# A change to a kernel

A Trainium2 kernel in Tile. Each change is traced through the code before it is run; then its result is given, and at the end why.

## The reference

~~~python
import jax, jax.numpy as jnp
from jax import lax
import numpy as np
D_MODEL = 1024
BATCH = 1
SEQ = 512
DEPTH = 2
N_MIXERS = 2
FOURIER_GROUPS = 4
FOURIER_GROUP_DIM = D_MODEL // FOURIER_GROUPS
RET_HEADS = 4
RET_QK_DIM = D_MODEL // RET_HEADS
RET_V_DIM = 2 * RET_QK_DIM
RET_CHUNK = 128
ROPE_BASE = 10000.0
D_FF = -(-8 * D_MODEL // (3 * 256)) * 256
EPS = 1e-6
kernel_name = "hybrid_fourier_retention_adaln_encoder"
def rmsnorm(x, g):
    xf = x.astype(jnp.float32)
    y = xf * lax.rsqrt(jnp.mean(xf * xf, axis=-1, keepdims=True) + EPS)
    return (y * g.astype(jnp.float32)).astype(x.dtype)
def modulate(h, shift, scale):
    return h * (1.0 + scale[:, None, :]) + shift[:, None, :]
def fourier_mixer(h, w_o):
    B, S, D = h.shape
    hg = h.astype(jnp.float32).reshape(B, S, FOURIER_GROUPS, FOURIER_GROUP_DIM)
    f = jnp.fft.fftn(hg, axes=(1, 3), norm="ortho").real.astype(h.dtype)
    return f.reshape(B, S, D) @ w_o
def rotary(x, pos):
    half = x.shape[-1] // 2
    inv_freq = ROPE_BASE ** (-jnp.arange(half, dtype=jnp.float32) / half)
    ang = pos[:, None] * inv_freq[None, :]
    cos, sin = jnp.cos(ang), jnp.sin(ang)
    x1, x2 = x[..., :half], x[..., half:]
    return jnp.concatenate([x1 * cos - x2 * sin, x1 * sin + x2 * cos], axis=-1)
def chunk_retention(q, k, v, log_gamma, inclusive):
    B, H, S, dk = q.shape
    dv = v.shape[-1]
    C = RET_CHUNK
    N = S // C
    to_chunks = lambda a: jnp.moveaxis(a.reshape(B, H, N, C, a.shape[-1]), 2, 0)
    qc, kc, vc = to_chunks(q), to_chunks(k), to_chunks(v)
    t = jnp.arange(C)
    diff = t[:, None] - t[None, :]
    mask = (diff >= 0) if inclusive else (diff > 0)
    lg = log_gamma.astype(jnp.float32)[:, None, None]
    dmask = jnp.where(mask, jnp.exp(jnp.where(mask, diff, 0).astype(jnp.float32) * lg), 0.0)
    tf = t.astype(jnp.float32)[None, :, None]
    q_decay = jnp.exp((tf + 1.0) * lg)
    k_decay = jnp.exp((C - 1.0 - tf) * lg)
    chunk_decay = jnp.exp(C * lg)
    def step(R, xs):
        qb, kb, vb = xs
        scores = jnp.einsum('bhtd,bhsd->bhts', qb, kb) * dmask
        inner = jnp.einsum('bhts,bhsv->bhtv', scores, vb)
        cross = jnp.einsum('bhtd,bhdv->bhtv', qb, R) * q_decay
        R = R * chunk_decay + jnp.einsum('bhsd,bhsv->bhdv', kb * k_decay, vb)
        return R, inner + cross
    R0 = jnp.zeros((B, H, dk, dv), jnp.float32)
    _, out = lax.scan(step, R0, (qc, kc, vc))
    return jnp.moveaxis(out, 0, 2).reshape(B, H, S, dv)
def retention_mixer(h, w_in, w_out, log_g_fwd, log_g_bwd):
    B, S, _ = h.shape
    H, dk, dv = RET_HEADS, RET_QK_DIM, RET_V_DIM
    proj = h @ w_in
    q, k, v, g = jnp.split(proj, [H * dk, 2 * H * dk, 2 * H * dk + H * dv], axis=-1)
    heads = lambda a, d: a.astype(jnp.float32).reshape(B, S, H, d).transpose(0, 2, 1, 3)
    pos = jnp.arange(S, dtype=jnp.float32)
    q = rotary(heads(q, dk), pos)
    k = rotary(heads(k, dk), pos) * (dk ** -0.5)
    v = heads(v, dv)
    y_fwd = chunk_retention(q, k, v, log_g_fwd, True)
    flip = lambda a: jnp.flip(a, axis=2)
    y_bwd = flip(chunk_retention(flip(q), flip(k), flip(v), log_g_bwd, False))
    y = y_fwd + y_bwd
    mu = jnp.mean(y, axis=-1, keepdims=True)
    var = jnp.mean(jnp.square(y - mu), axis=-1, keepdims=True)
    y = (y - mu) * lax.rsqrt(var + EPS)
    y = y.transpose(0, 2, 1, 3).reshape(B, S, H * dv).astype(h.dtype)
    return (jax.nn.silu(g) * y) @ w_out
def swiglu(h, w_in, w_out):
    gate, up = jnp.split(h @ w_in, 2, axis=-1)
    return (jax.nn.silu(gate) * up) @ w_out
def setup_inputs(seed: int = 0) -> dict:
    key = jax.random.key(seed)
    ks = jax.random.split(key, 14)
    D, F = D_MODEL, D_FF
    n_four = len(range(0, DEPTH, N_MIXERS))
    n_ret = len(range(1, DEPTH, N_MIXERS))
    ret_in_w = 2 * RET_HEADS * RET_QK_DIM + 2 * RET_HEADS * RET_V_DIM
    ret_v_w = RET_HEADS * RET_V_DIM
    nrm = lambda k, shape, s: jax.random.normal(k, shape, jnp.float32) * s
    return {
        "x": nrm(ks[0], (BATCH, SEQ, D), 1.0),
        "c": nrm(ks[1], (BATCH, D), 1.0),
        "w_ada": nrm(ks[2], (DEPTH, D, 6 * D), 0.5 * D ** -0.5),
        "b_ada": nrm(ks[3], (DEPTH, 6 * D), 0.01),
        "norm_mix_g": 1.0 + nrm(ks[4], (DEPTH, D), 0.02),
        "norm_ffn_g": 1.0 + nrm(ks[5], (DEPTH, D), 0.02),
        "w_fourier_out": nrm(ks[6], (n_four, D, D), D ** -0.5),
        "w_ret_in": nrm(ks[7], (n_ret, D, ret_in_w), D ** -0.5),
        "w_ret_out": nrm(ks[8], (n_ret, ret_v_w, D), ret_v_w ** -0.5),
        "w_ffn_in": nrm(ks[9], (DEPTH, D, 2 * F), D ** -0.5),
        "w_ffn_out": nrm(ks[10], (DEPTH, F, D), F ** -0.5),
        "final_norm_g": 1.0 + nrm(ks[11], (D,), 0.02),
        "w_ada_final": nrm(ks[12], (D, 2 * D), 0.5 * D ** -0.5),
        "b_ada_final": nrm(ks[13], (2 * D,), 0.01),
    }
def reference(x, c, w_ada, b_ada, norm_mix_g, norm_ffn_g, w_fourier_out, w_ret_in, w_ret_out,
              w_ffn_in, w_ffn_out, final_norm_g, w_ada_final, b_ada_final):
    hidx = jnp.arange(RET_HEADS, dtype=jnp.float32)
    log_g_fwd = jnp.log1p(-jnp.exp2(-5.0 - hidx))
    log_g_bwd = jnp.flip(log_g_fwd)
    c_act = jax.nn.silu(c)
    for i in range(DEPTH):
        mod = c_act @ w_ada[i] + b_ada[i]
        sh1, sc1, g1, sh2, sc2, g2 = jnp.split(mod, 6, axis=-1)
        h = modulate(rmsnorm(x, norm_mix_g[i]), sh1, sc1)
        j = i // N_MIXERS
        if i % N_MIXERS == 0:
            m = fourier_mixer(h, w_fourier_out[j])
        else:
            m = retention_mixer(h, w_ret_in[j], w_ret_out[j], log_g_fwd, log_g_bwd)
        x = x + g1[:, None, :] * m
        h = modulate(rmsnorm(x, norm_ffn_g[i]), sh2, sc2)
        x = x + g2[:, None, :] * swiglu(h, w_ffn_in[i], w_ffn_out[i])
    shf, scf = jnp.split(c_act @ w_ada_final + b_ada_final, 2, axis=-1)
    return modulate(rmsnorm(x, final_norm_g), shf, scf)
_drawn_inputs = setup_inputs
def setup_inputs(seed=0):
    import zlib
    import numpy as np
    out = dict(_drawn_inputs(seed))
    spreads = {}
    factors = {'b_ada': 3.445,
     'norm_mix_g': 6.683,
     'norm_ffn_g': 6.915,
     'final_norm_g': 2.977,
     'b_ada_final': 4.284}
    for name, (base, spread) in spreads.items():
        noise = np.random.default_rng([zlib.crc32(name.encode()), seed]).standard_normal(out[name].shape)
        drawn = base * np.exp(spread * noise) if base else spread * noise
        out[name] = __import__('jax').numpy.asarray(drawn.astype(out[name].dtype))
    for name, factor in factors.items():
        out[name] = (out[name] * factor).astype(out[name].dtype)
    return out
~~~

## The kernel

This version passes the check below. Parts that the changes do not touch are left out, as marked.

~~~python
import math
from contextlib import ExitStack
import numpy as np
import concourse.bass as bass
import concourse.tile as tile
from concourse import mybir
from concourse._compat import with_exitstack
from concourse.masks import make_identity
F32 = mybir.dt.float32
F32R = mybir.dt.float32r
I32 = mybir.dt.int32
AF = mybir.ActivationFunctionType
ALU = mybir.AluOpType
P = 128
D = 1024
S = 512
DEPTH = 2
H = 4
DK = 256
DV = 512
FF = 2816
EPS = 1e-6
NT = S // P
ND = D // P
UNITS = FF // 256
FFN_SUPER = [(0, 3), (3, 2), (5, 2), (7, 2), (9, 2)]
FFN_AFTER = {3: [0], 5: [1], 7: [2], 10: [3, 4]}
# ... lines 28 to 35 stand in the diff
        plan[name] = (w, layer, k0, nk, c0, nc)
    for n in range(2):
        for kp in range(4):
            put(("wo", n, kp), "w_fourier_out", 0, 2 * kp, 2, 512 * n, 512)
    for i in range(DEPTH):
# ... lines 41 to 46 left out
        for ch in range(6):
            for q in range(ND):
                put(("ada", i, ch, q), "w_ada", i, None, None, 1024 * ch + P * q, P)
    for ch in range(2):
# ... lines 51 to 62 left out
def _packed(inputs):
    parts, where = {}, {}
    for name, (w, layer, k0, nk, c0, nc) in _plan().items():
        src = inputs[w] if layer is None else inputs[w][layer]
# ... lines 67 to 74 left out
def _tables():
# ... lines 76 to 81 left out
    scale = 1.0 / math.sqrt(S * g)
    ch = np.concatenate([np.cos(ang) * scale, np.sin(ang) * scale], axis=1)
    half = DK // 2
# ... lines 85 to 87 left out
    rot = np.concatenate([np.cos(a), np.sin(a)], axis=1)
# ... lines 89 to 104 left out
def trunk(ctx, tc, A, where, out):
    nc = tc.nc
    pool = lambda name, bufs, **kw: ctx.enter_context(tc.tile_pool(name=name, bufs=bufs, **kw))
    const = pool("const", 1)
# ... lines 109 to 116 left out
    small = pool("small", 2)
    psum = pool("psum", 8, space=bass.MemoryType.PSUM)
    RS = -8192.0
    def ps():
        return psum.tile([P, 512], F32, name="ps")
    def t2k():
        return tmp.tile([P, 512], F32, name="t2k")
    def t4k(dtype=F32):
        return big.tile([P, D], dtype, name="t4k")
    def held(tag, dtype=F32R):
        return hpool.tile([P, D], dtype, name=tag)
    def tok(m):
        return slice(m * P, (m + 1) * P)
    def half(n):
        return slice(n * 512, (n + 1) * 512)
    def f32(ap):
        return ap.bitcast(F32)
    def k2(t):
        return t.rearrange("p (k c) -> p k c", k=2)
    def k4(t):
        return t.rearrange("p (k c) -> p k c", k=4)
    def split(dst_h, dst_l, src, low=None):
        nc.scalar.copy(out=dst_h, in_=src)
        (low or nc.vector).tensor_tensor(out=dst_l, in0=src, in1=f32(dst_h), op=ALU.subtract)
    def mm3(o, a, b, first, last, **kw):
        (ah, al), (bh, bl) = a, b
# ... lines 143 to 175 stand in the diff
    nc.scalar.activation(out=warm, in_=warm, func=AF.Silu)
    make_identity(nc, ident)
    program = []
    def add(fn, *needs):
        program.append((needs, fn))
    steps, at, fresh = [], {}, []
    state = {"step": 0, "load": 0, "piece": 0}
    loads, ready, mods, low_on, opening, wide = {}, {}, {}, {}, set(), set()
    def pieces_of(step):
        if step[0] == "ada" or len(step) != 5:
            return [step]
        kind, i, u, tag, _ = step
        if (kind, i, u) in opening:
# ... lines 189 to 203 left out
    def high_low(raw, on=None):
        h = highs.tile([P, D], F32R, name="high")
        low = lows.tile([P, D], F32R, name="low")
        split(h, low, raw, on)
        return h, low
    def use_next():
# ... lines 210 to 220 left out
        else:
            h, low = (k2(t) for t in high_low(loads.pop(step), on=low_on.get(step)))
            ready[step] = [(h[:, k, :], low[:, k, :]) for k in range(2)]
    def combined(step):
        kind, i, u, tag, _ = step
        r = lambda k, s: loads[kind, i, u, k, s]
        def minus(dst, p, q, eng=nc.gpsimd):
# ... lines 228 to 239 left out
        elif tag == "6":
            t2 = comb.tile([P, D], F32, name="t2")
# ... lines 242 to 249 left out
    def settle(key):
        last = at["ada", *key, ND - 1]
        while state["step"] <= last:
            use_next()
    def run():
        for needs, fn in program:
            if needs:
                upto = max(at[n] for n in needs) + 1 + LOOK
                while state["step"] < min(upto, len(steps)):
                    use_next()
            fn(*[ready.pop(n) for n in needs])
    def conditioning(step, t):
        _, i, ch, q = step
        n = i * 6 + ch
        if q == 0:
            mods[i, ch] = const.tile([P, ND], F32, name=f"mod{n}")
        v = mods[i, ch]
        nc.vector.scalar_tensor_tensor(
            out=t, in0=t, scalar=1.0, in1=c_act, op0=ALU.mult, op1=ALU.mult, accum_out=v[:, q : q + 1]
        )
# ... lines 270 to 473 stand in the diff
                for k in range(2):
# ... lines 475 to 480 stand in the diff
                for i in range(2):
                    g, s = (j + i) // 2, hs + i * P
                    for k in range(2):
                        nc.tensor.matmul(
                            o[:, i * hs : (i + 1) * hs], ch[:, k, s : s + P], a[g][:, k, hs:S], start=k == 0, stop=k == 1
                        )
                nc.scalar.copy(out=sq[j // 4][:, j % 4 : j % 4 + 2, :], in_=o.rearrange("p (j t) -> p j t", t=hs))
            for t in sq:
                nc.gpsimd.memset(t[:, :, 0:1], 0.0)
            settle((0, 0))
            for g in range(4):
                nc.vector.scalar_tensor_tensor(
                    out=a[g][:, :, 0], in0=mods[0, 0][:, 2 * g : 2 * g + 2], scalar=float(S), in1=a[g][:, :, 0],
                    op0=ALU.mult, op1=ALU.add,
                )
            whole = None
            for j in range(ND):
# ... lines 498 to 502 left out
                if j < 4:
                    parts = k2(held(f"a{j + 10}"))
                    t = t2k()
                else:
                    if j % 2 == 0:
                        whole = k2(held(f"a{j // 2 + 2}", F32))
                    t = whole[:, j % 2, :]
                nc.vector.tensor_tensor(out=t[:, 0:hs], in0=pc[:, 0:hs], in1=q, op=ALU.subtract)
                nc.vector.tensor_tensor(
                    out=t[:, hs + 1 : S], in0=pc[:, hs - 1 : 0 : -1], in1=q[:, hs - 1 : 0 : -1], op=ALU.add
                )
                nc.scalar.copy(out=t[:, hs : hs + 1], in_=pc[:, hs : hs + 1])
                if j < 4:
                    split(parts[:, 0, :], parts[:, 1, :], t)
                    f.append((parts[:, 0, :], parts[:, 1, :]))
                else:
                    f.append((t,))
        add(front)
        names = [[("wo", n, kp) for kp in range(4)] for n in range(2)]
# ... lines 522 to 530 stand in the diff
        def p(self, tag):
            add(lambda w: self.product(tag, w), (*self.key, tag, 0))
        def ps(self, tags):
            for tag in tags:
                self.p(tag)
        def product(self, tag, w):
            norm = made["norm"]
            if tag in "127":
                self.__dict__["xwz"["127".index(tag)]] = ps()
            o = {"1": "x", "2": "w", "6": "x", "7": "z", "5": "x", "3": "x", "4": "z"}[tag]
            o = self.__dict__[o]
            for j in range(2):
                for k in range(4):
                    a = [t[:, k, tok(j) if self.turned else slice(0, 256)] for t in norm.op(tag)]
# ... lines 545 to 551 left out
            plus = {"2": "c11", "5": "c22", "4": "c21"}
            with tc.high_priority(offset=URGENT):
                if tag in copies:
                    t = t2k()
                    nc.scalar.copy(out=t, in_=o)
                    self.__dict__[copies[tag]] = t
                if tag in plus:
                    t = self.__dict__[plus[tag]]
                    nc.vector.tensor_tensor(out=t, in0=t, in1=self.z if tag == "5" else o, op=ALU.add)
            if tag in "2534":
                t, c, done = {"2": (0, 0, "c11"), "5": (1, 1, "c22"), "3": (0, 1, "x"), "4": (1, 0, "c21")}[tag]
# ... lines 563 to 582 stand in the diff
        c = {}
        def quarter(t, s, a, in_psum):
            if s == 0:
                nc.scalar.activation(out=a, in_=a, func=AF.Silu)
# ... lines 587 to 590 left out
            if t == 0:
                c["hid"] = k2(t4k(F32R)), k2(t4k(F32R))
            h, low = c["hid"]
            sl = slice(t * 256, (t + 1) * 256)
            nc.vector.tensor_tensor(out=sg, in0=up, in1=sg, op=ALU.mult)
            split(h[:, :, sl], low[:, :, sl], k2(sg))
            if t == 1:
                hid.extend((h[:, j, :], low[:, j, :]) for j in range(2))
        return quarter
    def ffn(i, following):
        hid, tail = [], []
        units = [Unit("fi", i, u, swiglu(hid)) for u in range(UNITS)]
        def drain():
            if tail:
                tail.pop(0)()
        def out_of(s):
# ... lines 607 to 618 stand in the diff
            if n == 2:
                u.p("7")
                drain()
# ... lines 622 to 624 left out
            elif n > 2:
# ... lines 626 to 629 left out
                u.ps("675")
            tail.extend([lambda u=u: u.p("3"), lambda u=u: u.p("4")])
            for s in FFN_AFTER.get(n, []):
                out_of(s)
    def retention(i, following):
        r, tail, banks = {}, [], {}
        turns = lambda h, *ms: add(lambda: [turn(m, h) for m in ms])
# ... lines 637 to 648 stand in the diff
            nc.sync.dma_start(out=r["mask"][:, 0:MASK_W], in_=A["t_mask"][:, h * MASK_W : (h + 1) * MASK_W])
        def rotary():
            new = {}
            def quarter(t, s, a, in_psum):
                if s not in new:
                    new[s] = r["qk"[s]] = k2(t4k(F32R)), k2(t4k(F32R))
                hi, lo = new[s]
                sl = slice(t * 256, (t + 1) * 256)
                u, v = t2k(), t2k()
                nc.vector.tensor_tensor(out=k2(u), in0=k2(a), in1=r["rot"][:, :, sl], op=ALU.mult)
                nc.vector.tensor_tensor(out=k2(v), in0=k2(a), in1=r["rot"][:, ::-1, sl], op=ALU.mult)
                nc.vector.tensor_tensor(out=u[:, 0:256], in0=u[:, 0:256], in1=u[:, 256:512], op=ALU.subtract)
                nc.vector.tensor_tensor(out=u[:, 256:512], in0=v[:, 0:256], in1=v[:, 256:512], op=ALU.add)
                split(hi[:, :, sl], lo[:, :, sl], k2(u))
            return quarter
        def values_in():
            new = {}
            def quarter(t, s, a, in_psum):
# ... lines 667 to 669 left out
                sl = slice(s * 256, (s + 1) * 256)
# ... lines 671 to 684 left out
        def scores(st):
            sc = ps()
# ... lines 687 to 695 left out
        def values():
            y = [ps() for _ in range(NT)]
            for st in range(NT):
                p = r.pop(("p", st))
                vh, vl = r["v", st // 2]
                for m in range(NT):
                    mm3(
                        y[m], (p[:, 0, tok(m)], p[:, 1, tok(m)]), (vh[:, st % 2, :], vl[:, st % 2, :]), st == 0, st == NT - 1
                    )
                if st + 2 < NT:
                    scores(st + 2)
            r["yn"] = [k2(spot(3 + n)) for n in range(2)]
            for m in range(NT):
                st6 = small.tile([P, 6], F32, name="st6")
                mv = small.tile([P, 2], F32, name="mv")
                sc = small.tile([P, 1], F32, name="gn_scale")
                sh = small.tile([P, 1], F32, name="gn_shift")
                nc.vector.bn_stats(out=st6, in_=y[m])
                nc.vector.bn_aggr(out=mv, in_=st6)
                rs = rsqrt_of(mv[:, 1:2], 1.0)
                nc.vector.tensor_scalar(out=sc, in0=rs, scalar1=1.0 / RS, scalar2=None, op0=ALU.mult)
                nc.vector.scalar_tensor_tensor(out=sh, in0=mv[:, 0:1], scalar=-1.0, in1=sc, op0=ALU.mult, op1=ALU.mult)
                nc.scalar.activation(
                    out=r["yn"][m // 2][:, m % 2, :], in_=y[m], func=AF.Identity, scale=sc, bias=sh
                )
            if "early" in r:
                times(*r.pop("early"))
        def turn(m, h):
            o = ps()
            for k in range(4):
                nc.tensor.transpose(o[:, tok(k)], r["yn"][m // 2][:, m % 2, tok(k)], ident)
            if h < H - 1:
                if m == 0:
                    r["z", h] = scratch.tile([P, 4, S], F32, name=f"z{h}")
                t = t2k()
                nc.scalar.copy(out=t, in_=o)
                nc.sync.dma_start(out=r["z", h][:, :, tok(m)], in_=k4(t))
                return
            if m == 0:
                r["z"] = [(k2(t4k(F32R)), k2(t4k(F32R))) for _ in range(2)]
            for k in range(2):
                zh, zl = r["z"][k]
                split(zh[:, :, tok(m)], zl[:, :, tok(m)], k2(o[:, k * 256 : (k + 1) * 256]))
        def load_z(h, tags):
            parts = [k2(held(t) if tags else t4k(F32R)) for t in tags or range(4)]
            r["zz", h] = [parts[0:2], parts[2:4]]
            for k in range(4):
                t = t2k()
                nc.sync.dma_start(out=t, in_=r["z", h][:, k, :])
                zh, zl = r["zz", h][k // 2]
                split(zh[:, k % 2, :], zl[:, k % 2, :], t)
# ... lines 747 to 769 stand in the diff
                v = unit("v", h)
                v.p("1")
                drain()
                v.p("2")
                drain()
                add(lambda h=h: load_mask(h))
                v.ps("675")
                later(v)
            else:
                add(lambda: load_mask(0))
            add(lambda: scores(0))
            drain()
            add(lambda: scores(1))
            drain()
            add(values)
# ... lines 785 to 791 stand in the diff
                qk.p("1")
                drain()
                qk.p("2")
# ... lines 795 to 801 left out
        add(lambda: load_z(0, None))
        g.ps("12")
        add(lambda: load_z(1, ["a0", "a7", "a1", "a8"]))
        g.ps("67")
        add(lambda: load_z(2, ["a2", "a9", "a4", "a11"]))
# ... lines 807 to 810 left out
        g.p("4")
        out_piece(1, 0, 0)
        turns(H - 1, 0, 1)
# ... lines 814 to 831 stand in the diff
        start = len(program)
        fn(*args)
        return [n for needs, _ in program[start:] for n in needs]
    def mix(blocks, extra, skip, every):
        order = list(blocks[:skip])
        for n, b in enumerate(blocks[skip:]):
            if extra and n % every == 0:
                order.append(extra.pop(0))
            order.append(b)
        assert not extra
        return order
# ... lines 843 to 852 stand in the diff
    steps += mix(f1, chunk(DEPTH, 0) + chunk(DEPTH, 1), 8, 2)
    at.update({n: i for i, n in enumerate(steps)})
    fresh += [p for s in steps for p in pieces_of(s)]
    run()
def kernel(**inputs):
    import concourse.bacc as bacc
    from concourse.bass_utils import run_bass_kernel_spmd
    inputs = {k: np.asarray(v) for k, v in inputs.items()}
    arrays, where = _packed(inputs)
    f32 = np.float32
    def cols(v):
        return np.ascontiguousarray(v.reshape(ND, P).T)
# ... lines 865 to 877 stand in the diff
    for name, a in arrays.items():
# ... lines 879 to 886 stand in the diff
~~~

## The check

Each version is built for the chip and then run in the instruction-level simulator with its race detector on. The run must end, and the outputs must be finite and agree with the reference within bounds. A version can fail by a data race, a semaphore race, a deadlock, NaN or inf, wrong values, a read of memory that it has not written, or a refusal by the build. The simulator fills memory that was never written with NaN and refuses most reads of bytes that still belong to an earlier tile. Tile gives a tile its slot at its first write; tiles of one tag take their slots in the order in which the code first writes them, while other ready work may be reordered; a deadlock over slots is found when the kernel is built. The race detector takes semaphore waits and drains, with what follows from them, as order. Queue order serves between TensorE's matmuls and transposes, except in the row-tile case below; on another engine it does not order a compute instruction's write after an earlier compute instruction's read, whatever the distance. It also counts as data races, when nothing orders them, two engines on one PSUM bank and 32-partition quadrant, reads included; two matmuls from different row tiles of one tiling mode into one bank and quadrant; and two Pool instructions in which different Q7 cores both read or both write the same 16 partitions, the cores being counted from each operand's start partition. A wait on an engine's compute instruction covers its earlier compute instructions. Most reads of SBUF or PSUM bytes last written under another tensor's name are refused, padding included.

## Change 1, to the kernel above

~~~diff
--- before.py
+++ after.py
@@ -28,8 +28,9 @@
 MASK_W = 896
 LOOK = 4
 LOADS = 4
+SUMS = 2
+SCALE = 4
 URGENT = 500
-TURNS = {(2, 1, 0): 0, (3, 0, 2): 1}
 def _plan():
     plan = {}
     def put(name, w, layer, k0, nk, c0, nc):
@@ -143,33 +144,34 @@
         nc.tensor.matmul(o, ah, bh, start=first, stop=False, **kw)
         nc.tensor.matmul(o, ah, bl, start=False, stop=False, **kw)
         nc.tensor.matmul(o, al, bh, start=False, stop=last, **kw)
-    def rsqrt_of(v, scale, plus=EPS):
-        y = small.tile([P, 1], F32, name="rs_y")
-        m = small.tile([P, 1], F32, name="rs_m")
-        u = small.tile([P, 1], F32, name="rs_u")
-        nc.vector.tensor_scalar(out=m, in0=v, scalar1=scale, scalar2=plus, op0=ALU.mult, op1=ALU.add)
+    def rsqrt_of(v, scale, n=1):
+        y, m, u = (small.tile([P, n], F32, name=f"rs_{c}{n}") for c in "ymu")
+        nc.vector.tensor_scalar(out=m, in0=v, scalar1=scale, scalar2=EPS, op0=ALU.mult, op1=ALU.add)
         nc.vector.tensor_scalar(
             out=y.bitcast(I32), in0=m.bitcast(I32), scalar1=-0.5, scalar2=float(0x5F3759DF), op0=ALU.mult, op1=ALU.add
         )
         s = 1.0
         for _ in range(3):
-            nc.vector.scalar_tensor_tensor(out=u, in0=y, scalar=m, in1=y, op0=ALU.mult, op1=ALU.mult)
+            if n == 1:
+                nc.vector.scalar_tensor_tensor(out=u, in0=y, scalar=m, in1=y, op0=ALU.mult, op1=ALU.mult)
+            else:
+                nc.vector.tensor_tensor(out=u, in0=y, in1=y, op=ALU.mult)
+                nc.vector.tensor_tensor(out=u, in0=u, in1=m, op=ALU.mult)
             nc.vector.scalar_tensor_tensor(out=y, in0=u, scalar=-3.0 * s * s, in1=y, op0=ALU.add, op1=ALU.mult)
             s = -2.0 * s**3
         assert s == RS
         return y
     c_act = const.tile([P, D], F32, name="c_act")
-    gains = const.tile([P, 4 * ND], F32, name="gains")
+    gains = const.tile([P, 5 * ND], F32, name="gains")
     bias = const.tile([P, 14 * ND], F32, name="bias")
-    gfin = const.tile([P, ND], F32, name="gfin")
-    gate = {}
-    def new_gate():
-        gate["now"] = spot(4)
-        return gate["now"]
     scratch = pool("scratch", 1, space=bass.MemoryType.DRAM)
     def spot(n, dtype=F32):
         return xpool.tile([P, D], dtype, name=f"x{n}")
-    x = [spot(m) for m in range(NT)]
+    x = [spot(n) for n in range(4)]
+    def xt(j):
+        return x[j // 2][:, half(j % 2)]
+    ones = const.tile([P, 1], F32, name="ones")
+    nc.vector.memset(ones, 1.0)
     ident = const.tile([P, P], F32, name="ident")
     warm = small.tile([P, 1], F32, name="warm")
     nc.vector.memset(warm, 0.0)
@@ -270,204 +272,201 @@
         if q < ND - 1:
             return
         nc.vector.tensor_tensor(out=v, in0=v, in1=bias[:, n * ND : (n + 1) * ND], op=ALU.add)
-        if i == DEPTH and ch == 1:
-            nc.vector.scalar_tensor_tensor(out=v, in0=v, scalar=1.0, in1=gfin, op0=ALU.add, op1=ALU.mult)
-            nc.vector.tensor_scalar(out=v, in0=v, scalar1=1.0 / RS, scalar2=None, op0=ALU.mult)
-        elif i < DEPTH and ch in (1, 4):
+        if (i, ch) == (DEPTH, 1) or i < DEPTH and ch in (1, 4):
             g = 2 * i + (ch == 4)
             nc.vector.scalar_tensor_tensor(
                 out=v, in0=v, scalar=1.0, in1=gains[:, g * ND : (g + 1) * ND], op0=ALU.add, op1=ALU.mult
             )
-    def broadcast(key, r):
-        settle(key)
-        for n in range(2):
-            o = ps()
-            for j in range(4):
-                k = 4 * n + j
-                nc.tensor.transpose(o[:, tok(j)], mods[key][:, k : k + 1].broadcast_to([P, P]), ident)
-            nc.scalar.copy(out=r[:, half(n)], in_=o)
-    part_ss = {}
-    def square(m, n, t):
-        ss = small.tile([P, 1], F32, name=f"ss{n}")
-        nc.scalar.activation(out=t[:, half(n)], in_=x[m][:, half(n)], func=AF.Square, accum_out=ss)
-        return ss
-    def first_half(m):
-        t = t4k()
-        ss = square(m, 0, t)
-        nc.vector.tensor_scalar(out=ss, in0=ss, scalar1=1.0 / D, scalar2=EPS, op0=ALU.mult, op1=ALU.add)
-        part_ss[m] = t, ss
-    def normed(m):
-        if m not in part_ss:
-            first_half(m)
-        t, ss = part_ss.pop(m)
-        return t, rsqrt_of(square(m, 1, t), 1.0 / D, ss)
+    def part(t):
+        return slice(t * 256, (t + 1) * 256)
     class Norm:
         def __init__(self, i, sc, sh):
             self.key = (i, sc), (i, sh)
-            self.xn = {}
+            self.sq, self.stat = {}, {}
             self.start()
-        def stats(self, m):
-            t, r = normed(m)
-            nc.vector.tensor_scalar(out=t, in0=x[m], scalar1=r, scalar2=1.0 / RS, op0=ALU.mult, op1=ALU.mult)
-            self.xn[m] = t
-        def turn(self, m):
+        def square(self, t, j):
+            if j % 2 == 0:
+                self.sq[t, j // 2] = t2k()
+            nc.scalar.activation(out=self.sq[t, j // 2][:, part(j % 2)], in_=xt(j)[:, part(t)], func=AF.Square)
+        def sums(self, t, j):
+            if j == 0:
+                self.stat[t] = ps()
+            for c in range(2):
+                nc.tensor.matmul(
+                    self.stat[t][:, c : c + 1], self.sq[t, j // 2][:, part(j % 2)][:, tok(c)], ones,
+                    start=j == c == 0, stop=j == ND - 1, skip_group_check=True,
+                )
+        def scale(self, t):
             for k in self.key:
                 settle(k)
-            scale, shift = (mods[k] for k in self.key)
-            t = self.xn.pop(m)
+            o = ps()
+            with tc.high_priority(offset=URGENT):
+                r = rsqrt_of(self.stat[t][:, 0:2], 1.0 / D, 2)
+                for c in range(2):
+                    nc.tensor.transpose(o[:, tok(c)], r[:, c : c + 1].broadcast_to([P, P]), ident)
+                self.spread(t, o[:, 0:256])
+        def modulated(self, t, j, r, dst):
+            sc, sh = (mods[k][:, j : j + 1] for k in self.key)
+            nc.vector.scalar_tensor_tensor(out=dst, in0=xt(j)[:, part(t)], scalar=sc, in1=r, op0=ALU.mult, op1=ALU.mult)
+            nc.scalar.activation(out=dst, in_=dst, func=AF.Identity, bias=sh)
+        def spread(self, t, r):
             for k in range(2):
-                o = ps()
-                t2 = t[:, half(k)]
+                q = t4k()
                 for j in range(4):
-                    d = 4 * k + j
-                    nc.tensor.transpose(o[:, tok(j)], t[:, tok(d)], ident)
-                with tc.high_priority(offset=URGENT):
-                    for j in range(4):
-                        d = 4 * k + j
-                        sc, sh = scale[:, d : d + 1], shift[:, d : d + 1]
-                        if k == 0:
-                            nc.scalar.activation(out=t2[:, tok(j)], in_=o[:, tok(j)], func=AF.Identity, scale=sc, bias=sh)
-                        else:
-                            nc.vector.tensor_scalar(
-                                out=t2[:, tok(j)], in0=o[:, tok(j)], scalar1=sc, scalar2=sh, op0=ALU.mult, op1=ALU.add
-                            )
-                    self.placed(m, k, t2.rearrange("p (j t) -> p j t", t=P))
+                    self.modulated(t, 4 * k + j, r, q[:, part(j)])
+                self.placed(t, k, q)
     class Quarters(Norm):
         TAGS = {"1": 0, "2": 1, "6": 2, "3": 3, "7": 4, "5": 5, "4": 6}
         def start(self):
             self.h, self.l, self.q = {}, {}, {}
-        def placed(self, m, k, t):
-            c = tok(m % 2)
-            self.q[m, k] = t
+        def placed(self, t, k, q):
             def parts(tag, src):
-                if tag not in self.h:
-                    n = self.TAGS[tag]
-                    self.h[tag], self.l[tag] = k4(held(f"a{n}")), k4(held(f"a{n + 7}"))
-                split(self.h[tag][:, :, c], self.l[tag][:, :, c], src)
-            def combine(eng, dst, p, q, op):
-                eng.tensor_tensor(out=dst, in0=p, in1=q, op=op)
-            if m < 2:
-                parts("12"[k], t)
-            elif k == 1:
-                a11, a12, a21, a22 = (self.q.pop(n) for n in ((m - 2, 0), (m - 2, 1), (m, 0), (m, 1)))
-                s3 = t2k().rearrange("p (j t) -> p j t", t=P)
-                combine(nc.vector, s3, a11, a21, ALU.subtract)
-                parts("7", s3)
-                combine(nc.vector, a21, a21, a22, ALU.add)
-                combine(nc.vector, a11, a21, a11, ALU.subtract)
-                parts("6", a11)
+                n = self.TAGS[tag]
+                h, low = held(f"a{n}"), held(f"a{n + 7}")
+                split(h, low, src)
+                self.h[tag], self.l[tag] = k4(h), k4(low)
+            def combine(dst, p, q, op):
+                nc.vector.tensor_tensor(out=dst, in0=p, in1=q, op=op)
+            self.q[t, k] = q
+            if t == 0:
+                parts("12"[k], q)
+            elif k == 0:
+                a11 = self.q[0, 0]
+                combine(a11, a11, q, ALU.subtract)
+                parts("7", a11)
+            else:
+                s3, a12, a21 = (self.q.pop(n) for n in ((0, 0), (0, 1), (1, 0)))
+                combine(a21, a21, q, ALU.add)
+                parts("4", q)
+                combine(q, q, s3, ALU.subtract)
+                parts("6", q)
                 parts("5", a21)
-                combine(nc.vector, a12, a12, a11, ALU.subtract)
+                combine(a12, a12, q, ALU.subtract)
                 parts("3", a12)
-                parts("4", a22)
         def op(self, t):
             return self.h[t], self.l[t]
-    class Final:
-        def __init__(self):
-            self.shift, self.scale = held("a0", F32), held("a1", F32)
-            broadcast((DEPTH, 0), self.shift)
-            broadcast((DEPTH, 1), self.scale)
-        def stats(self, m):
-            t, r = normed(m)
-            for n, eng in ((1, nc.gpsimd), (0, nc.vector)):
-                c = half(n)
-                nc.vector.scalar_tensor_tensor(
-                    out=t[:, c], in0=x[m][:, c], scalar=r, in1=self.scale[:, c], op0=ALU.mult, op1=ALU.mult
-                )
-                eng.tensor_tensor(out=t[:, c], in0=t[:, c], in1=self.shift[:, c], op=ALU.add)
-                nc.sync.dma_start(out=out[tok(m), c], in_=t[:, c])
-        def turn(self, m):
+    class Final(Norm):
+        def start(self):
             pass
-    def add_gated(m, n, o):
-        c = half(n)
-        t = t2k()
-        nc.vector.tensor_tensor(out=t, in0=o, in1=gate["now"][:, c], op=ALU.mult)
-        nc.vector.tensor_tensor(out=x[m][:, c], in0=x[m][:, c], in1=t, op=ALU.add)
-    def out_product(a, names, tail):
+        def spread(self, t, r):
+            for j in range(0, ND, 2):
+                y = t2k()
+                for k in range(2):
+                    self.modulated(t, j + k, r, y[:, part(k)])
+                nc.sync.dma_start(out=out[j * P : (j + 2) * P, part(t)].rearrange("(k p) t -> p k t", p=P), in_=k2(y))
+    def add_gated(key, j, sl, o):
+        nc.vector.scalar_tensor_tensor(
+            out=xt(j)[:, sl], in0=o, scalar=mods[key][:, j : j + 1], in1=xt(j)[:, sl], op0=ALU.mult, op1=ALU.add
+        )
+    def out_product(a, names, key, tail):
         last = 2 * len(names[0]) - 1
         for n in range(2):
             banks = []
             for i, name in enumerate(names[n]):
                 def act(w, n=n, i=i, banks=banks):
                     if i == 0:
-                        banks += [ps() for _ in range(NT)]
-                    for m in range(NT):
+                        settle(key)
+                        banks += [ps() for _ in range(4)]
+                    for j in range(4):
                         for k, b in enumerate(w):
                             kt = 2 * i + k
-                            mm3(banks[m], [t[:, tok(m)] for t in a(kt)], b, kt == 0, kt == last)
+                            mm3(banks[j], [t[:, tok(j)] for t in b], a(kt), kt == 0, kt == last)
                         if 2 * i + 1 == last:
-                            add_gated(m, n, banks[m])
+                            add_gated(key, 4 * n + j, slice(0, S), banks[j])
                 add(act, name)
                 if tail:
                     tail.pop(0)()
-    def out_product_last(a, names, following, late=0, before=None, banks=None):
-        def act(*w):
-            w = w[: len(w) // 2], w[len(w) // 2 :]
-            w = [[b for piece in p for b in piece] for p in w]
-            nxt = following()
-            made["norm"] = nxt
-            waiting = []
-            def finish(m, n, o):
+    def out_product_last(a, names, key, following, late=0):
+        w, waiting, squared = {}, [], []
+        def act(t, n, *pieces):
+            if (t, n) == (0, 0):
+                made["norm"] = following()
+            nxt = made["norm"]
+            if t == 0:
+                w[n] = [b for piece in pieces for b in piece]
+            def finish(t, j, o):
                 with tc.high_priority(offset=URGENT):
-                    add_gated(m, n, o)
-                    if n == 0:
-                        first_half(m)
+                    add_gated(key, j, part(t), o)
+                    nxt.square(t, j)
+                squared.append((t, j))
+            for c in range(4):
+                j = 4 * n + c
+                o = ps()[:, 0:256]
+                for k, b in enumerate(w[n]):
+                    first, last = k == 0, k == len(w[n]) - 1
+                    b, m = [p[:, tok(c)] for p in b], [p[:, part(t)] for p in a(k)]
+                    if len(b) == 2:
+                        mm3(o, b, m, first, last)
                     else:
-                        nxt.stats(m)
-            for m in range(NT):
-                for n in range(2):
-                    o = banks[m, n] if banks else ps()
-                    for k, b in enumerate(w[n]):
-                        if (m, n, k) in TURNS:
-                            nxt.turn(TURNS[m, n, k])
-                        first, last = k == 0 and not banks, k == len(w[n]) - 1
-                        if len(b) == 2:
-                            mm3(o, [t[:, tok(m)] for t in a(k)], b, first, last)
-                        else:
-                            nc.tensor.matmul(o, a(k)[0][:, tok(m)], b[0], start=first, stop=last)
-                    waiting.append((m, n, o))
-                    if m >= late:
-                        if before and m == late and n == 0:
-                            before()
-                        while waiting:
-                            finish(*waiting.pop(0))
-        add(act, *names[0], *names[1])
+                        nc.tensor.matmul(o, b[0], m[0], start=first, stop=last)
+                waiting.append((t, j, o))
+                g = t * ND + j
+                if g >= late:
+                    settle(key)
+                    while waiting:
+                        finish(*waiting.pop(0))
+                for _ in range(2):
+                    if len(squared) > SUMS:
+                        nxt.sums(*squared.pop(0))
+                if g == ND - 1 + SCALE:
+                    nxt.scale(0)
+        for t in range(2):
+            for n in range(2):
+                add(lambda *p, t=t, n=n: act(t, n, *p), *(names[n] if t == 0 else ()))
+    def last_sums():
+        for j in range(ND - SUMS, ND):
+            made["norm"].sums(1, j)
     made = {}
     def fourier():
         hs = S // 2
         f = []
         def front():
             tab = []
+            xin = []
             for m in range(NT):
-                nc.sync.dma_start(out=x[m], in_=A["x"][tok(m), :])
+                t = t4k()
+                nc.sync.dma_start(out=t, in_=A["x"][tok(m), :])
+                xin.append(t)
                 t = t2k()
                 nc.sync.dma_start(out=t, in_=A["t_seq"][:, m * S : (m + 1) * S])
                 tab.append(t)
             nc.sync.dma_start(out=c_act, in_=A["c"].broadcast_to([P, D]))
             nc.sync.dma_start(out=gains, in_=A["gains"])
             nc.sync.dma_start(out=bias, in_=A["b"])
-            nc.sync.dma_start(out=gfin, in_=A["g_final"])
             cht = t4k()
             nc.sync.dma_start(out=cht, in_=A["t_ch"])
             ch = k2(cht)
             issue(LOADS)
-            banks = [ps() for _ in range(ND)]
+            banks = {}
+            def turn(m):
+                for k in range(2):
+                    o = ps()
+                    for j in range(4):
+                        nc.tensor.transpose(o[:, tok(j)], xin[m][:, tok(4 * k + j)], ident)
+                    for i in range(2):
+                        nc.scalar.copy(out=k2(x[2 * k + i])[:, :, tok(m)], in_=k2(o[:, part(i)]))
             for m in range(NT):
                 tabs = k2(held(f"a{m}"))
                 xh, xl = held(f"a{m + 4}"), held(f"a{m + 8}")
                 nc.gpsimd.tensor_scalar(out=tabs[:, 0, :], in0=tab[m], scalar1=1.0, scalar2=0.0, op0=ALU.mult, op1=ALU.add)
                 nc.gpsimd.tensor_tensor(out=tabs[:, 1, :], in0=tab[m], in1=f32(tabs[:, 0, :]), op=ALU.subtract)
-                _, r = normed(m)
-                nc.scalar.mul(out=xh, in_=x[m], mul=r)
+                ss = small.tile([P, 1], F32, name="ss")
+                nc.scalar.activation(out=xl, in_=xin[m], func=AF.Square, accum_out=ss)
+                r = rsqrt_of(ss, 1.0 / D)
+                nc.scalar.mul(out=xh, in_=xin[m], mul=r)
                 nc.vector.scalar_tensor_tensor(
-                    out=xl, in0=x[m], scalar=r, in1=f32(xh), op0=ALU.mult, op1=ALU.subtract
+                    out=xl, in0=xin[m], scalar=r, in1=f32(xh), op0=ALU.mult, op1=ALU.subtract
                 )
+                if m == 0:
+                    turn(0)
                 for d in range(ND):
+                    if m == 0:
+                        banks[d] = ps()
                     mm3(banks[d], (xh[:, tok(d)], xl[:, tok(d)]), (tabs[:, 0, :], tabs[:, 1, :]), m == 0, m == NT - 1)
             nc.scalar.activation(out=c_act, in_=c_act, func=AF.Silu)
+            nc.vector.tensor_scalar(out=gains, in0=gains, scalar1=1.0 / RS, scalar2=None, op0=ALU.mult)
             settle((0, 1))
-            scale = small.tile([P, ND], F32, name="scale")
-            nc.vector.tensor_scalar(out=scale, in0=mods[0, 1], scalar1=1.0 / RS, scalar2=None, op0=ALU.mult)
+            scale = mods[0, 1]
             a = []
             for g in range(4):
                 t = k2(held(f"a{g}", F32))
@@ -475,6 +474,8 @@
                     d = 2 * g + k
                     nc.scalar.mul(out=t[:, k, :], in_=banks[d], mul=scale[:, d : d + 1])
                 a.append(t)
+            for m in range(1, NT):
+                turn(m)
             sq = [k4(t4k()) for _ in range(2)]
             for j in range(0, ND, 2):
                 o = ps()
@@ -522,9 +523,7 @@
         for n in names:
             for name in n[:2]:
                 low_on[name] = nc.gpsimd
-        out_product_last(
-            lambda k: f[k], names, lambda: Quarters(0, 4, 3), late=1, before=lambda: broadcast((0, 2), new_gate())
-        )
+        out_product_last(lambda k: f[k], names, (0, 2), lambda: Quarters(0, 4, 3), late=6)
     class Unit:
         def __init__(self, kind, i, u, quarter, turned=False, urgent=0):
             self.key, self.quarter, self.turned, self.urgent = (kind, i, u), quarter, turned, urgent
@@ -563,20 +562,17 @@
                 with tc.high_priority(offset=self.urgent):
                     self.quarter(t, c, self.__dict__[done], tag == "3")
     def first_units(u0, u1, u2):
-        turn = lambda m: add(lambda: made["norm"].turn(m))
         for u in (u0, u1, u2):
             opening.add(u.key)
             for t in ("126" if u is u0 else "1" if u is u1 else "2"):
                 low_on[(*u.key, t, 0)] = nc.gpsimd
         wide.add(u1.key)
         u0.p("1")
+        add(last_sums)
         u0.p("2")
-        turn(2)
-        u1.p("1")
-        u1.p("2")
-        turn(3)
-        u2.p("1")
-        u2.p("2")
+        add(lambda: made["norm"].scale(1))
+        u1.ps("12")
+        u2.ps("12")
         for u, t in ((u0, "7"), (u0, "6"), (u1, "7"), (u0, "5"), (u1, "6"), (u0, "3"), (u0, "4"), (u1, "5")):
             u.p(t)
     def swiglu(hid):
@@ -607,12 +603,10 @@
             u0, nu = FFN_SUPER[s]
             names = [[("fo", i, u, n) for u in range(u0, u0 + nu)] for n in range(2)]
             a = lambda k: hid[2 * u0 + k]
-            if s == 0:
-                add(lambda: broadcast((i, 5), new_gate()))
             if s + 1 < len(FFN_SUPER):
-                out_product(a, names, tail)
+                out_product(a, names, (i, 5), tail)
             else:
-                out_product_last(a, names, following)
+                out_product_last(a, names, (i, 5), following)
         first_units(*units[:3])
         for n in range(1, UNITS):
             u = units[n]
@@ -637,12 +631,12 @@
         def drain():
             if tail:
                 tail.pop(0)()
-        def keep_x(ms):
-            for m in ms:
-                r["x", m] = scratch.tile([P, D], F32, name=f"keep{m}")
-                nc.sync.dma_start(out=r["x", m], in_=x[m])
-        def load_rot():
-            r["rot"] = k2(spot(0))
+        def keep_x():
+            for n in range(4):
+                r["x", n] = scratch.tile([P, D], F32, name=f"keep{n}")
+                nc.sync.dma_start(out=r["x", n], in_=x[n])
+        def load_rot(n):
+            r["rot"] = k2(spot(n))
             nc.sync.dma_start(out=r["rot"], in_=A["t_rot"].rearrange("p (k t) -> p k t", t=S))
         def load_mask(h):
             r["mask"] = spot(0)
@@ -747,23 +741,29 @@
         def out_piece(h, kp, n):
             def act(w):
                 if h == kp == 0:
-                    for m in range(NT):
-                        banks[m, n] = ps()
+                    settle((i, 2))
+                    banks[n] = [ps() for _ in range(4)]
                 zh, zl = r["zz", h][kp]
-                for m in range(NT):
+                end = (h, kp) == (H - 2, 1)
+                for j in range(4):
                     for k, b in enumerate(w):
-                        mm3(banks[m, n], (zh[:, k, tok(m)], zl[:, k, tok(m)]), b, h == kp == k == 0, False)
+                        mm3(
+                            banks[n][j], [t[:, tok(j)] for t in b], (zh[:, k, :], zl[:, k, :]), h == kp == k == 0,
+                            end and k == 1,
+                        )
+                    if end:
+                        add_gated((i, 2), 4 * n + j, slice(0, S), banks[n][j])
             add(act, ("ro", h, n, kp))
         def unit(kind, h):
             quarter, turned = {"qk": (rotary, False), "v": (values_in, True), "g": (gated, True)}[kind]
             return Unit(kind, 0, h, quarter(), turned, URGENT)
         def later(u):
             tail.extend([lambda: u.p("3"), lambda: u.p("4")])
-        add(lambda: (keep_x([0]), load_rot()))
+        add(lambda: load_rot(4))
         v = unit("v", 0)
         g = unit("g", 0)
         first_units(unit("qk", 0), v, g)
-        add(lambda: keep_x(range(1, NT)))
+        add(keep_x)
         later(v)
         for h in range(H):
             if h:
@@ -785,7 +785,7 @@
             if h:
                 g = unit("g", h)
             if h + 1 < H:
-                add(load_rot)
+                add(lambda: load_rot(0))
                 g.ps("12675" if h else "765")
                 later(g)
                 qk = unit("qk", h + 1)
@@ -814,18 +814,14 @@
         out_piece(1, 1, 0)
         turns(H - 1, 2, 3)
         def back():
-            for m in range(NT):
-                x[m] = spot(m)
-                nc.sync.dma_start(out=x[m], in_=r["x", m])
-            broadcast((i, 2), new_gate())
-        for h, kp, n in [(0, 0, 1), (0, 1, 1), (1, 0, 1), (1, 1, 1), (2, 0, 0), (2, 1, 0), (2, 0, 1), (2, 1, 1)]:
-            if (h, kp, n) == (0, 0, 1):
-                add(back)
+            for n in range(4):
+                x[n] = spot(n)
+                nc.sync.dma_start(out=x[n], in_=r["x", n])
+        add(back)
+        for h, kp, n in [(2, 0, 0), (2, 1, 0)] + [(h, kp, 1) for h in range(H - 1) for kp in range(2)]:
             out_piece(h, kp, n)
         names = [[("ro", H - 1, n, kp) for kp in range(2)] for n in range(2)]
-        out_product_last(
-            lambda k: [t[:, k % 2, :] for t in r["z"][k // 2]], names, following, banks=banks
-        )
+        out_product_last(lambda k: [t[:, k % 2, :] for t in r["z"][k // 2]], names, (i, 2), following)
     def chunk(i, ch):
         return [("ada", i, ch, q) for q in range(ND)]
     def phase(fn, *args):
@@ -843,10 +839,9 @@
     wo = phase(fourier)
     f0 = phase(ffn, 0, lambda: Quarters(1, 1, 0))
     re = phase(retention, 1, lambda: Quarters(1, 4, 3))
-    f1 = phase(ffn, 1, Final)
+    f1 = phase(ffn, 1, lambda: Final(DEPTH, 1, 0))
     cut = next(n for n, name in enumerate(re) if name[0] == "ro")
     re1, re2 = re[:cut], re[cut:]
-    wo.sort(key=lambda n: n[2] // 2)
     steps += chunk(0, 1) + chunk(0, 0) + wo + chunk(0, 2) + chunk(0, 4) + chunk(0, 3)
     steps += mix(f0, chunk(0, 5) + chunk(1, 1) + chunk(1, 0) + chunk(1, 2) + chunk(1, 4), 8, 2)
     steps += re1 + mix(re2, chunk(1, 3) + chunk(1, 5), 2, 1)
@@ -865,13 +860,14 @@
     arrays["x"] = np.ascontiguousarray(inputs["x"][0])
     arrays["c"] = inputs["c"].reshape(1, D)
     arrays["gains"] = np.concatenate(
-        [cols(inputs[n][i]) for i in range(DEPTH) for n in ("norm_mix_g", "norm_ffn_g")], axis=1
+        [cols(inputs[n][i]) for i in range(DEPTH) for n in ("norm_mix_g", "norm_ffn_g")]
+        + [cols(inputs["final_norm_g"])],
+        axis=1,
     )
     arrays["b"] = np.concatenate(
         [cols(b) for b in inputs["b_ada"].reshape(-1, D)] + [cols(b) for b in inputs["b_ada_final"].reshape(-1, D)],
         axis=1,
     )
-    arrays["g_final"] = cols(inputs["final_norm_g"])
     arrays.update(_tables())
     nc = bacc.Bacc("TRN2", target_bir_lowering=False, num_devices=1)
     A, feeds = {}, {}
@@ -879,8 +875,8 @@
         a = np.ascontiguousarray(a)
         feeds[f"in_{name}"] = a
         A[name] = nc.dram_tensor(f"in_{name}", a.shape, mybir.dt.from_np(a.dtype), kind="ExternalInput").ap()
-    out = nc.dram_tensor("out_y", (S, D), F32, kind="ExternalOutput").ap()
+    out = nc.dram_tensor("out_y", (D, S), F32, kind="ExternalOutput").ap()
     with tile.TileContext(nc) as tc:
         trunk(tc, A, where, out)
     r = run_bass_kernel_spmd(nc, [feeds], core_ids=[0])
-    return np.asarray(r.results[0]["out_y"]).reshape(1, S, D)
+    return np.ascontiguousarray(np.asarray(r.results[0]["out_y"]).T).reshape(1, S, D)
~~~

### Trace

1. Hunks in order.
   - Constants: `SUMS = 2` and `SCALE = 4` arrive, `TURNS` goes.
   - `rsqrt_of` gains width n (tags `rs_y1`, `rs_y2` and so on). `gains` grows to 40 columns; `gfin` and the gate tile go. `x` becomes four feature-major tiles read by `xt(j)`; `ones` is new.
   - `Norm` becomes `square`, `sums`, `scale`, `spread`. `Quarters.placed` works on token halves t and feature halves k. `Final` becomes a `Norm`. `add_gated` becomes one `scalar_tensor_tensor`, and `out_product` and `out_product_last` swap matmul operands.
   - `front` loads x into four `t4k` tiles and transposes them into x0..x3.
   - `first_units` adds `last_sums` and `scale(1)`.
   - The ffn drops its broadcast. Retention moves rot to `spot(4)` first, keeps x later, changes `out_piece` and `back`.
   - `f1` gets `Final(DEPTH, 1, 0)`, the wo sort goes, the host packs five gains, and the output is (D, S), transposed on the host.

2. Are `gains` scaled before use? `front` is program entry 0 and has no needs, so no `use_next` runs before it; `issue(LOADS)` is the only earlier call on the weight stream. `out=gains, in0=gains, scalar1=1.0 / RS` precedes `settle((0, 1))`. The final norm takes g = 2·2+0 = 4, columns 32..39, which the host's fifth entry fills. This agrees.

3. Does `turn(m)` place features correctly? For k=0, the bank holds features 0..3 at `tok(0..3)`; i=1 copies `part(1)` (features 2, 3) to the two halves of x[1]. `xt(2)` is x[1] half 0 and `xt(3)` half 1. For k=1, i=1 gives features 6, 7 in x[3]. m=0 fills columns 0..127, m=3 fills 384..511. All bytes of x0..x3 are written before any gated add. PSUM: turn(0) takes two banks ahead of the eight Fourier banks, and its copies need only `xin[0]`, so the two come free; turns 1..3 follow the evacuation.

4. Does the swapped product have the right shape? For n=1, c=2: `b` is `[P, 128]` of 512 output columns, `m` is `[P, 256]` tokens, so o is features 6 by 256 tokens. `scalar_tensor_tensor` has one PSUM input, o, with xt(6) in SBUF, which respects the PSUM page of the Trainium skill (one tensor input from PSUM at most). With late=6, g=0..6 leaves seven banks waiting, within the pool's eight.

5. Are sums complete when `scale(0)` reads them? With late=0 the first pop is at g=2 and one follows per g, so eight are popped by g=9. With late=6, g=6 pops two, g=7 two, g=8 two, g=9 two, then one each. `scale(0)` comes at g = 7+4 = 11. Either way `(0,7)` is in. `start=j == c == 0` clears the whole bank's bits once; column 1's first write finds its bit clear and overwrites, as the same page states. At g=15 fourteen have been popped, and (1,6), (1,7) remain. That matches the range in `last_sums`.

6. Scale and modulation. `rsqrt_of(..., 2)` computes y·y·m and then the same (u−3s²)·y, equal to the n=1 form. The broadcast transpose makes row values r[token] in 256 columns, exactly those that `spread` reads. x·sc·r has the factor RS/RS. Closed.

7. The Winograd forms. At t=1, k=0: q[0,0] becomes a11−a21, tag 7. At k=1: a21+a22 is tag 5, a22 is tag 4, q = a22−(a11−a21) = a21+a22−a11 is tag 6, a12 minus that is tag 3. These are the earlier sums. Tags 1 and 2 use a0, a7, a1, a8 at g=11; the Fourier operands then still live are a4, a5, a10..a13, whose reuse starts only at `scale(1)`.

8. Retention spots. Rot goes to x4 while `xt` is still read in `scale(1)`; `add(keep_x)` follows `first_units`, then the mask takes x0, and `yn` takes x3 and x4 after the first qk unit is finished. `back` reloads x0..x3 before the first `end` product (2,1,0). n=0's banks are freed by the gated add there before n=1's are needed. The size of `big` is left out; no cycle shows in the printed lines.

9. Who runs the second token half for `Final`? `out_product_last` contains only `nxt.scale(0)`, at g=11. The calls with 1 are `add(last_sums)` and `add(lambda: made["norm"].scale(1))`, both inside `first_units`. The callers of `first_units` are `ffn` and `retention`, each at its start:
   - the first ffn's start finishes the `Quarters(0, 4, 3)` that the Fourier phase began;
   - retention's start finishes `Quarters(1, 1, 0)`;
   - the second ffn's start finishes `Quarters(1, 4, 3)`.

   Following `Final` by hand: `f1 = phase(ffn, 1, lambda: Final(DEPTH, 1, 0))` is the last phase. Its last added entries are the four `act` calls of `out_product_last`. After it come `cut`, the step lists, `at`, `fresh` and `run()`; none adds a program entry.

10. Could unseen lines do it? The remaining left-out lines are unchanged from the earlier version, and neither `last_sums` nor `scale(1)` existed there. `run()` is printed in full and ends with the last program entry. `Final` defines only `start` and `spread`; nothing in it starts the second half. The four acts give t=1 its gated adds and squares, and sums up to (1,5), but (1,6), (1,7) and the scale never come.

11. What is stored? `spread(0, ...)` runs j = 0, 2, 4, 6 and stores rows 0..1023, columns `part(0)` = 0..255. The only other `out=out[...]` store was in the removed `Final.stats`. Columns 256..511 of `out_y` are stored by nobody. The host transposes the array, so tokens 256..511 of the result are whatever the output tensor held at first. The simulator fills unwritten memory with NaN, so half of the result is not finite. An output buffer started at zero would give wrong values instead.

12. Remaining places, briefly. `stat[1]` of Final stays unread, which blocks nothing. Host: (D, S) is transposed and reshaped to (1, 512, 1024), consistent. The `(k p) t -> p k t` view is on the DRAM side, and the SBUF side is `k2(y)` with partitions in dim 0.

13. Weighing. The missing second half of the last norm is certain on every schedule. Slot cycles through left-out pool sizes are only possible, and none was traced. No printed line shows a race. The forecast is a run that ends with NaN in tokens 256 to 511 of the output, with wrong finite values as the lesser alternative should the output start at zero.

Verdict before the run: it produces NaN or inf (chance of passing: 3 in 100).

### Result

The version produced NaN or inf.

~~~text
output 0 (1, 512, 1024): relative error nan (under 2e-2 is asked for); farthest at (0, 256, 0): nan for 0.5864837765693665; 262144 of 524288 elements are not finite
~~~

## Trying a fix

Steps 9 to 11 found this fault. The farthest index (0, 256, 0) is the first token that `Final` never stores, and 262144 is 256 tokens times 1024 features. The last phase must itself supply the sums of (1, 6) and (1, 7) and `scale(1)`.

~~~diff
--- before.py
+++ after.py
@@ -841,4 +841,6 @@
     re = phase(retention, 1, lambda: Quarters(1, 4, 3))
     f1 = phase(ffn, 1, lambda: Final(DEPTH, 1, 0))
+    add(last_sums)
+    add(lambda: made["norm"].scale(1))
     cut = next(n for n, name in enumerate(re) if name[0] == "ro")
     re1, re2 = re[:cut], re[cut:]
~~~

The two entries run after the four `act` calls, when (1, 6) and (1, 7) are the only pairs without sums. `scale(1)` then stores columns 256 to 511 in four pieces. It takes one more bank, after all products, and four more `t2k` tiles, each freed by its store. The remaining risk is a wrong value that the NaN hid or a race in the two added entries. The exact count of 262144 suggests a finite first half, so passing is likely. Chance of passing: 88 in 100.

The patched version passed the check.

The run confirms that the two entries after the last phase complete the output: every element is finite, and the output agrees with the reference within the bound. It also shows that no race, wrong value or slot cycle lay behind the NaN in the simulator; the patched version was not run on a chip. The patch cures the fault, keeps the whole change and adds no ordering beyond the missing work.

## Why change 1 failed

The rule comes from the code: every output column needs a store. Before the change `Final.stats(m)`, called for each m from `out_product_last`, stored every row itself, so the last norm needed no later phase to finish it.

A chip would be harmed too: no instruction of the failing version writes the second token half, whatever the buffer first holds (not run).

The trace in hindsight. The forecast before the run was right. Steps 9 to 11 decided it, and they hold: the callers of `first_units`, the end of the program, and the columns that `spread(0, ...)` stores. The result settles the doubt of step 11 over the start value of the output, which is NaN and not zero, and that of steps 8 and 13 over slots: the run ended, so no slot cycle stopped the build. Step 8 left the size of `big` open, since its line is left out; step 10 rested on unchanged left-out lines adding no call. With the two missing entries added, the output of both halves agrees with the reference within the bound, which supports the reading of the sums, the scale and the product forms in steps 3 to 7.

To carry over. When a change splits a stage into a part done by its producer and a remainder done at the start of the next consumer, check the last instance, which has no such consumer, and count that its stores cover the whole output.
